# A change to a kernel

A Trainium2 kernel in Tile. Each change is traced through the code before it is run; then its result is given, and at the end why.

## The inputs

From the reference program:

~~~python
D_MODEL = 1024
BATCH = 1
SEQ = 512
DEPTH = 2
N_MEM = 256
HEAD_DIM = 64
N_MEM_HEADS = 4
MEM_WIDTH = N_MEM_HEADS * HEAD_DIM
CONV_WIDTH = D_MODEL - MEM_WIDTH
CONV_K = 3
N_Q_HEADS = CONV_WIDTH // HEAD_DIM
N_KV_HEADS = 4
GROUP = N_Q_HEADS // N_KV_HEADS
Q_WIDTH = N_Q_HEADS * HEAD_DIM
KV_WIDTH = N_KV_HEADS * HEAD_DIM
A_PROJ = 3 * CONV_WIDTH + MEM_WIDTH
B_PROJ = Q_WIDTH + MEM_WIDTH
WINDOW = 128
BLOCK = 128
REL_BUCKETS = 32
REL_MAX_DIST = 128
D_FF = ((8 * D_MODEL + 3 * 256 - 1) // (3 * 256)) * 256
N_A = DEPTH // 2
N_B = DEPTH - N_A
EPS = 1e-5
kernel_name = 'yoco_shortconv_swa_sink_hybrid'
_drawn_inputs = setup_inputs
def setup_inputs(seed: int = 0) -> dict:
    key = jax.random.key(seed)
    ks = jax.random.split(key, 20)
    def nrm(k, shape, scale):
        return jax.random.normal(k, shape, jnp.float32) * scale
    def gain(k, shape):
        return 1.0 + nrm(k, shape, 0.05)
    return {
        'x': nrm(ks[0], (BATCH, SEQ, D_MODEL), 1.0),
        'mem': nrm(ks[1], (BATCH, N_MEM, D_MODEL), 1.0),
        'norm_mix': gain(ks[2], (DEPTH, D_MODEL)),
        'norm_ffn': gain(ks[3], (DEPTH, D_MODEL)),
        'a_w_in': nrm(ks[4], (N_A, D_MODEL, A_PROJ), D_MODEL ** -0.5),
        'a_conv_w': nrm(ks[5], (N_A, CONV_K, CONV_WIDTH), CONV_K ** -0.5),
        'a_w_out': nrm(ks[6], (N_A, CONV_WIDTH + MEM_WIDTH, D_MODEL), (CONV_WIDTH + MEM_WIDTH) ** -0.5),
        'kv_norm': gain(ks[7], (D_MODEL,)),
        'w_kv': nrm(ks[8], (D_MODEL, 2 * KV_WIDTH), D_MODEL ** -0.5),
        'b_w_q': nrm(ks[9], (N_B, D_MODEL, B_PROJ), D_MODEL ** -0.5),
        'b_sinks': nrm(ks[10], (N_B, N_Q_HEADS), 0.5),
        'b_w_out': nrm(ks[11], (N_B, Q_WIDTH + MEM_WIDTH, D_MODEL), (Q_WIDTH + MEM_WIDTH) ** -0.5),
        'rel_bias': nrm(ks[12], (REL_BUCKETS, N_Q_HEADS), 0.5),
        'mem_norm': gain(ks[13], (D_MODEL,)),
        'w_mem_kv': nrm(ks[14], (DEPTH, D_MODEL, 2 * MEM_WIDTH), D_MODEL ** -0.5),
        'w_gate': nrm(ks[15], (DEPTH, D_MODEL, D_FF), D_MODEL ** -0.5),
        'w_up': nrm(ks[16], (DEPTH, D_MODEL, D_FF), D_MODEL ** -0.5),
        'w_down': nrm(ks[17], (DEPTH, D_FF, D_MODEL), D_FF ** -0.5),
        'final_norm': gain(ks[18], (D_MODEL,)),
    }
def setup_inputs(seed=0):
    import zlib
    import numpy as np
    out = dict(_drawn_inputs(seed))
    spreads = {}
    factors = {'kv_norm': 6.881, 'b_sinks': 8.0, 'mem_norm': 8.0}
    for name, (base, spread) in spreads.items():
        noise = np.random.default_rng([zlib.crc32(name.encode()), seed]).standard_normal(out[name].shape)
        drawn = base * np.exp(spread * noise) if base else spread * noise
        out[name] = __import__('jax').numpy.asarray(drawn.astype(out[name].dtype))
    for name, factor in factors.items():
        out[name] = (out[name] * factor).astype(out[name].dtype)
    return out
~~~

## The kernel

This version passes the check below.

~~~python
import math
from contextlib import ExitStack
import concourse.bass as bass
import concourse.tile as tile
from concourse import mybir
from concourse.masks import make_identity
from concourse._compat import with_exitstack
F32 = mybir.dt.float32
FR = mybir.dt.float32r
AF = mybir.ActivationFunctionType
ALU = mybir.AluOpType
AX = mybir.AxisListType
P = 128
D = 1024
S = 512
KD = D // P
N_MEM = 256
HD = 64
N_MEM_HEADS = 4
N_Q_HEADS = 12
N_KV_HEADS = 4
GROUP = N_Q_HEADS // N_KV_HEADS
CONV_WIDTH = 768
NCH = CONV_WIDTH // P
CONV_K = 3
WINDOW = 128
REL_BUCKETS = 32
REL_MAX_DIST = 128
D_FF = 2816
KF = D_FF // P
EPS = 1e-5
SCALE = HD ** -0.5
BIG = -1.0e30
NB = S // P
ORDER_A = (0, 1, 2, 6, 3, 7, 4, 5)
ORDER_B = (6, 7, 0, 1, 2, 3, 4, 5)
HEAD_STEPS, QUERY_STEPS, SOFTMAX_STEPS, SPLIT_STEPS = 2, 3, 7, 3
AHEAD = 2
WARM = 7
G_MIX0, G_MIX1, G_FFN0, G_FFN1, G_KV, G_MEM, G_FIN = (8 * i for i in range(7))
C_CONV = 56
C_SINK = C_CONV + NCH * CONV_K
N_SMALL = C_SINK + N_Q_HEADS
@with_exitstack
def yoco_kernel(ctx: ExitStack, tc: tile.TileContext, io: dict):
    nc = tc.nc
    const = ctx.enter_context(tc.tile_pool(name="const", bufs=1))
    slots = ctx.enter_context(tc.tile_pool(name="slots", bufs=6))
    wraw = ctx.enter_context(tc.tile_pool(name="wraw", bufs=2))
    wspl = ctx.enter_context(tc.tile_pool(name="wspl", bufs=3))
    tmp = ctx.enter_context(tc.tile_pool(name="tmp", bufs=3))
    psum = ctx.enter_context(tc.tile_pool(name="psum", bufs=8, space=bass.MemoryType.PSUM))
    def slot(name, dt=F32, n=S):
        t = slots.tile([P, S], dt, tag="s", name=name)
        return t if n == S else t[:, :n]
    def wide(name, dt=FR):
        return slots.tile([P, 2, S], dt, tag="d", name=name, bufs=31)
    def probs(name):
        t = slots.tile([P, 2, S], F32, tag="p", name=name, bufs=3)
        return t.rearrange("p a (b j) -> p (a b) j", j=256)
    def pair_of(name):
        t = wide(name)
        return t[:, 0, :], t[:, 1, :]
    def ps(name):
        return psum.tile([P, 512], F32, tag="ps", name=name)
    def mm3(out, w, x, first, last):
        nc.tensor.matmul(out, lhsT=w[0], rhs=x[0], start=first, stop=False)
        nc.tensor.matmul(out, lhsT=w[0], rhs=x[1], start=False, stop=False)
        nc.tensor.matmul(out, lhsT=w[1], rhs=x[0], start=False, stop=last)
    def split(src, hi, lo):
        nc.scalar.copy(out=hi, in_=src)
        nc.vector.tensor_tensor(out=lo, in0=src, in1=hi.bitcast(F32), op=ALU.subtract)
    def scaled_split(src, g, hi, lo):
        nc.scalar.activation(hi, src, AF.Copy, scale=g)
        nc.vector.scalar_tensor_tensor(out=lo, in0=src, scalar=g, in1=hi.bitcast(F32),
                                       op0=ALU.mult, op1=ALU.subtract)
        return hi, lo
    small = const.tile([P, N_SMALL], F32, name="small")
    nc.scalar.dma_start(out=small, in_=io["small"])
    ident = const.tile([P, P], F32, name="ident")
    make_identity(nc, ident)
    ones = const.tile([P, P], F32, name="ones")
    nc.vector.memset(ones, 1.0)
    mhalf = const.tile([P, 4], F32, name="mhalf")
    nc.vector.memset(mhalf, -0.5)
    loaded = const.tile([P, 1], F32, name="loaded")
    nc.scalar.activation(loaded, ones[:, 0:1], AF.Square)
    warm = ps("warm")
    for i in range(WARM):
        nc.tensor.matmul(warm[:, :P], lhsT=ones, rhs=ones, start=True, stop=True)
    def gain(c, k):
        return small[:, c + k:c + k + 1]
    def weight_order():
        def mem_kv(i):
            yield from (io["w_mem_k"][i, m] for m in range(2))
            yield from (io["w_mem_v"][i, c] for c in range(2))
        def out(w0, w1):
            yield from (w0[k] for k in range(4))
            yield from (w1[m] for m in range(4))
        def ffn(i):
            for f in range(KF):
                yield io["w_gate"][i, f]
                yield io["w_up"][i, f]
            for m in range(KD):
                for c in range(0, KF, 8):
                    yield io["w_down"][i, m][:, c * P:min(c + 8, KF) * P]
        yield from (io["a_w0"][k] for k in range(KD))
        yield from (io["a_w_in"][2 + i] for i in range(3))
        yield from (io["a_w_in"][5 + i] for i in range(3))
        yield from mem_kv(0)
        yield from (io["a_w_in"][i] for i in (0, 1, 8, 9, 10))
        yield from mem_kv(1)
        yield from (io["a_w_in"][i] for i in (11, 12, 13))
        yield from out(io["a_w_out0"], io["a_w_out"])
        yield from ffn(0)
        yield from (io["b_w_q"][NCH + m] for m in range(2))
        yield from (io["w_k"][m] for m in range(2))
        yield from (io["w_v"][c] for c in range(2))
        yield from (io["b_w_q"][m] for m in range(NCH))
        yield from out(io["b_w_out0"], io["b_w_out"])
        yield from ffn(1)
    def weight_stream():
        def load(n, src):
            w = src.shape[-1]
            raw = wraw.tile([P, D], F32, tag="raw", name=f"raw{n}")[:, :w]
            hi = wspl.tile([P, D], FR, tag="whi", name=f"whi{n}")[:, :w]
            lo = wspl.tile([P, D], FR, tag="wlo", name=f"wlo{n}")[:, :w]
            if n == 0:
                for c in range(0, w, 256):
                    nc.sync.dma_start(out=raw[:, c:c + 256], in_=src[:, c:c + 256])
                    split(raw[:, c:c + 256], hi[:, c:c + 256], lo[:, c:c + 256])
                return hi, lo
            nc.sync.dma_start(out=raw, in_=src)
            split(raw, hi, lo)
            return hi, lo
        ready = []
        for n, src in enumerate(weight_order()):
            ready.append(load(n, src))
            if len(ready) > AHEAD:
                yield ready.pop(0)
        yield from ready
    weights = weight_stream()
    def cols(w, k, n=P):
        return tuple(t[:, k * n:(k + 1) * n] for t in w)
    class Background:
        def __init__(self):
            self.now, self.items, self.heads, self.n, self.next_head = 0, [], [], 0, 0
        def after(self, steps, fn):
            self.n += 1
            self.items.append((self.now + steps, self.n, fn))
            self.items.sort(key=lambda i: i[:2])
        def tick(self):
            self.now += 1
            while self.items and self.items[0][0] <= self.now:
                self.items.pop(0)[2]()
            if self.heads and self.now >= max(self.next_head, self.heads[0][0]):
                self.next_head = max(self.next_head + HEAD_STEPS, self.now + HEAD_STEPS - 0.5)
                self.heads.pop(0)[1]()
        def until(self, done):
            while not done():
                self.tick()
    bg = Background()
    x = [const.tile([P, S], F32, name=f"x{k}") for k in range(KD)]
    class Norm:
        def __init__(self, name, n=S, split_last=False):
            self.name, self.n, self.ready, self.split_last = name, n, 0, split_last
            self.acc = tmp.tile([P, n], F32, tag=f"sqacc{n}", name=f"sqa_{name}", bufs=1)
            self.row = tmp.tile([P, n], F32, tag=f"rb{n}", name=f"rb_{name}", bufs=1)
            self.col = const.tile([P, 4], F32, name=f"rcol_{name}")
            self.parts, self.row_psum = {}, {}
        def add(self, src, k, t0=0, t1=None):
            t1 = self.n if t1 is None else t1
            if k == 0:
                nc.scalar.activation(self.acc, src, AF.Square)
                return
            sq = slot(f"sq_{self.name}{k}_{t0}", F32, t1 - t0)
            nc.scalar.activation(sq, src, AF.Square)
            if k < KD - 1 or not self.split_last:
                nc.gpsimd.tensor_tensor(out=self.acc, in0=self.acc, in1=sq, op=ALU.add)
            if k == KD - 1:
                self.parts[t0] = (sq, t1)
        def column(self, t0=0):
            sq, t1 = self.parts[t0]
            nt, name = (t1 - t0) // P, f"{self.name}{t0}"
            pss = ps(f"ss_{name}")
            for t in range(nt):
                parts = (self.acc[:, t0:t1], sq) if self.split_last else (self.acc[:, t0:t1],)
                for i, a in enumerate(parts):
                    nc.tensor.matmul(pss[:, t:t + 1], lhsT=a[:, t * P:(t + 1) * P], rhs=ones[:, 0:1],
                                     start=i == 0, stop=i == len(parts) - 1)
            r = self.col[:, t0 // P:t1 // P]
            nc.vector.tensor_scalar(out=r, in0=pss[:, :nt], scalar1=1.0 / D, scalar2=EPS,
                                    op0=ALU.mult, op1=ALU.add)
            self.last = nc.gpsimd.tensor_tensor(out=r, in0=r, in1=mhalf[:, :nt], op=ALU.pow).ins
        def finish(self, t0=0, copied=True):
            t1 = self.parts[t0][1]
            pb = ps(f"rb_{self.name}{t0}")[:, :t1 - t0]
            for t in range(t0, t1, P):
                nc.tensor.transpose(out=pb[:, t - t0:t - t0 + P], in_=self.col[:, t // P:t // P + 1].broadcast_to([P, P]),
                                    identity=ident)
            self.row_psum[t0] = pb
            if copied:
                nc.scalar.copy(out=self.row[:, t0:t1], in_=pb)
            self.ready = t1
        def later(self, first, second, t0=0):
            bg.after(first, lambda: self.column(t0))
            bg.after(second, lambda: self.finish(t0))
    def project(xg, name, nk=KD):
        acc = ps(f"p_{name}")
        for k in range(nk):
            if k % 8 == 0:
                w = next(weights)
            mm3(acc, cols(w, k % 8), xg[k], k == 0, k == nk - 1)
            if k % 2 == 1:
                bg.tick()
        return acc
    def times_r(acc, norm, name, scale=None):
        bg.until(lambda: norm.ready == S)
        t = slot(name)
        if scale is None:
            nc.vector.tensor_tensor(out=t, in0=acc, in1=norm.row, op=ALU.mult)
        else:
            nc.vector.scalar_tensor_tensor(out=t, in0=acc, scalar=scale, in1=norm.row, op0=ALU.mult, op1=ALU.mult)
        return t
    def stack_k(src, dst, n, off):
        for e in range(2):
            s_ = src[e * HD:(e + 1) * HD]
            d = dst[e]
            own = slice(e * HD, (e + 1) * HD)
            oth = slice((1 - e) * HD, (2 - e) * HD)
            nc.scalar.copy(out=d[own, 0, off:off + n], in_=s_)
            nc.scalar.copy(out=d[oth, 0, off:off + n], in_=s_)
            hi = d[own, 0, off:off + n].bitcast(F32)
            nc.vector.tensor_tensor(out=d[own, 1, off:off + n], in0=s_, in1=hi, op=ALU.subtract)
            nc.vector.tensor_tensor(out=d[oth, 1, off:off + n], in0=s_, in1=hi, op=ALU.subtract)
    def stack_q(t, name):
        out = pair_of(name)
        for e in range(2):
            q = out[e]
            own = slice(e * HD, (e + 1) * HD)
            oth = slice((1 - e) * HD, (2 - e) * HD)
            nc.scalar.copy(out=q[own], in_=t[own])
            nc.vector.tensor_tensor(out=q[oth], in0=t[own], in1=q[own].bitcast(F32), op=ALU.subtract)
        return out
    def stack_v(src, dst):
        vv = dst.rearrange("p (h two d) -> p h two d", two=2, d=HD)
        sv = src.rearrange("p (h d) -> p h d", d=HD)
        nc.scalar.copy(out=vv[:, :, 0, :], in_=sv)
        nc.vector.tensor_tensor(out=vv[:, :, 1, :], in0=sv, in1=vv[:, :, 0, :].bitcast(F32), op=ALU.subtract)
    def small_tile(name):
        return tmp.tile([P, NB], F32, tag=name.split("_")[0], name=name)
    def transposed(p, name, parts):
        out = []
        for c, part in enumerate(parts):
            n = len(part) * P
            pt = ps(f"pt_{name}_{c}")
            for i, piece in enumerate(part):
                nc.tensor.transpose(out=pt[:, i * P:(i + 1) * P], in_=piece, identity=ident)
            hi, lo = pair_of(f"pt_{name}_{c}")
            split(pt[:, :n], hi[:, :n], lo[:, :n])
            out.append((hi, lo))
        return out
    def gather(pv, pair, e, name):
        lo = slot(f"avlo_{name}")[:HD]
        nc.scalar.copy(out=lo, in_=pv[HD:P])
        nc.vector.tensor_tensor(out=pair[e * HD:(e + 1) * HD], in0=pv[0:HD], in1=lo, op=ALU.add)
    ycat = [None] * KD
    def finish_pair(k, pair, name):
        hi, lo = pair_of(f"yp_{name}")
        split(pair, hi, lo)
        ycat[k] = (hi, lo)
    def add_pair(k, head, name):
        state = {}
        def start(e):
            if e == 0:
                state["pair"] = slot(f"y_{name}")
            s2 = head(e, state["pair"])
            def second():
                s3 = s2()
                def third():
                    s3()
                    if e == 1:
                        finish_pair(k, state["pair"], name)
                bg.after(SPLIT_STEPS, third)
            bg.after(SOFTMAX_STEPS, second)
        bg.heads += [(bg.now + QUERY_STEPS, lambda e=e: start(e)) for e in range(2)]
    def mem_head(q, kst, vst, h, norm, pair, e, name):
        p = probs(f"pm_{name}")
        mx, neg, den, rs = (small_tile(f"{t}_{name}") for t in ("mx", "neg", "den", "rs"))
        lgs = []
        for c in range(2):
            lg = ps(f"lg_{name}_{c}")
            for b in range(2):
                qb = q[:, (2 * c + b) * P:(2 * c + b + 1) * P]
                for z in range(2):
                    nc.tensor.matmul(lg[:, b * 256:(b + 1) * 256], lhsT=qb, rhs=kst[:, z, :N_MEM],
                                     start=z == 0, stop=z == 1)
            lv = lg.rearrange("p (b j) -> p b j", j=256)
            lgs.append(lv)
            nc.vector.tensor_reduce(out=mx[:, 2 * c:2 * c + 2], in_=lv, axis=AX.X, op=ALU.max)
        nc.vector.tensor_scalar(out=rs, in0=norm.col, scalar1=SCALE, scalar2=None, op0=ALU.mult)
        nc.vector.scalar_tensor_tensor(out=neg, in0=mx, scalar=-1.0, in1=rs, op0=ALU.mult, op1=ALU.mult)
        for b in range(NB):
            nc.scalar.activation(p[:, b, :], lgs[b // 2][:, b % 2, :], AF.Exp, bias=neg[:, b:b + 1],
                                 scale=rs[:, b:b + 1], accum_out=den[:, b:b + 1])
        nc.vector.reciprocal(out=den, in_=den)
        nc.gpsimd.tensor_tensor(out=p, in0=p, in1=den.unsqueeze(2).broadcast_to([P, NB, 256]), op=ALU.mult)
        def second():
            pt = transposed(p, name, [[p[:, b, c * P:(c + 1) * P] for b in range(NB)] for c in range(2)])
            def third():
                pv = ps(f"pv_{name}")
                for c in range(2):
                    v = vst[c][:, h * P:(h + 1) * P]
                    for z in range(2):
                        nc.tensor.matmul(pv, lhsT=v, rhs=pt[c][z], start=c == 0 and z == 0, stop=c == 1 and z == 1)
                gather(pv, pair, e, name)
            return third
        return second
    memn = []
    nM = Norm("m", N_MEM)
    def mem_load():
        raws = []
        for c in range(2):
            m = wide(f"mem{c}", F32).rearrange("p a b -> p (a b)")
            nc.sync.dma_start(out=m, in_=io["memT"][c])
            raws += [m[:, k * N_MEM:(k + 1) * N_MEM] for k in range(4)]
        for k in range(KD):
            nM.add(raws[k], k)
        return raws
    def mem_scale():
        nM.finish()
        for k in range(KD):
            nc.vector.tensor_tensor(out=raws[k], in0=raws[k], in1=nM.row, op=ALU.mult)
            if k % 2 == 0:
                both = wide(f"memn{k}")
            part = both[:, k % 2, :]
            memn.append(scaled_split(raws[k], gain(G_MEM, k), part[:, :N_MEM], part[:, N_MEM:]))
    def mem_kv(i):
        kst = []
        for m in range(2):
            both = wide(f"mk{i}_{m}").rearrange("p a (z n) -> p a z n", z=2)
            kst += [both[:, e] for e in range(2)]
            w = next(weights)
            acc = ps(f"mk{i}_{m}")
            for k in range(KD):
                mm3(acc[:, :N_MEM], cols(w, k), memn[k], k == 0, k == KD - 1)
                if k == 3:
                    bg.tick()
            stack_k(acc[:, :N_MEM], kst[2 * m:2 * m + 2], N_MEM, 0)
            bg.tick()
        acc = [ps(f"mv{i}_{t}") for t in range(2)]
        for c in range(2):
            w = next(weights)
            for k in range(4):
                for t in range(2):
                    xk = tuple(q[:, t * P:(t + 1) * P] for q in memn[4 * c + k])
                    mm3(acc[t][:, :256], xk, cols(w, k, 256), c == 0 and k == 0, c == 1 and k == 3)
                if k % 2:
                    bg.tick()
        vst = pair_of(f"mvs{i}")
        for t in range(2):
            stack_v(acc[t][:, :256], vst[t])
        return kst, vst
    def add_mem_pair(q, kv, m, norm, name):
        def head(e, pair):
            h = 2 * m + e
            return mem_head(q[e], kv[0][h], kv[1], h, norm, pair, e, f"{name}{h}")
        add_pair(NCH + m, head, f"{name}_{m}")
    def conv(j, block):
        u = times_r(block(0), nA, f"u{j}")
        b = times_r(block(1), nA, f"b{j}")
        c = times_r(block(2), nA, f"c{j}")
        nc.gpsimd.tensor_tensor(out=u, in0=c, in1=u, op=ALU.mult)
        cw = C_CONV + j * CONV_K
        nc.scalar.activation(c, u, AF.Copy, scale=small[:, cw + 2:cw + 3])
        for i in (1, 2):
            nc.vector.scalar_tensor_tensor(out=c[:, i:], in0=u[:, :S - i], scalar=small[:, cw + 2 - i:cw + 3 - i],
                                           in1=c[:, i:], op0=ALU.mult, op1=ALU.add)
        nc.gpsimd.tensor_tensor(out=b, in0=b, in1=c, op=ALU.mult)
        hi, lo = pair_of(f"yc{j}")
        split(b, hi, lo)
        ycat[j] = (hi, lo)
    def channels(j):
        conv(j, lambda i: project(xg, f"cv{j}_{i}"))
    xg = []
    nA = Norm("a")
    first = [ps(f"first{m}") for m in range(6)]
    for k in range(KD):
        nc.sync.dma_start(out=x[k], in_=io["xT"][k])
        hi, lo = pair_of(f"xa_{k}")
        if k == 0:
            nc.vector.tensor_scalar(out=hi, in0=x[k], scalar1=gain(G_MIX0, k), scalar2=None, op0=ALU.mult)
            nc.vector.scalar_tensor_tensor(out=lo, in0=x[k], scalar=gain(G_MIX0, k), in1=hi.bitcast(F32),
                                           op0=ALU.mult, op1=ALU.subtract)
        else:
            scaled_split(x[k], gain(G_MIX0, k), hi, lo)
        xg.append((hi, lo))
        w = next(weights)
        for m in range(6):
            mm3(first[m], cols(w, m), xg[k], k == 0, k == KD - 1)
        nA.add(x[k], k)
    nA.later(2, 6)
    raws = mem_load()
    first_c2 = project(xg, "cv2_0")
    bg.until(lambda: nA.ready == S)
    for j in range(2):
        conv(j, lambda i: first[3 * j + i])
    bg.after(2, nM.column)
    bg.after(6, mem_scale)
    conv(2, lambda i: project(xg, f"cv2_{i}") if i else first_c2)
    channels(3)
    kv = mem_kv(0)
    for m in range(2):
        add_mem_pair(stack_q(project(xg, f"qa{m}"), f"qa{m}"), kv, m, nA, "ma")
    channels(4)
    mkv1 = mem_kv(1)
    channels(5)
    def residual(m, acc, norm, g, name):
        nc.vector.tensor_tensor(out=x[m], in0=acc, in1=x[m], op=ALU.add)
        xs = scaled_split(x[m], gain(g, m), *pair_of(f"{name}_{m}"))
        norm.add(x[m], m)
        return xs
    def out_proj(order, norm, g, name):
        acc = [ps(f"{name}{m}") for m in range(4)]
        for k in range(KD):
            if k % 2 == 0:
                w = next(weights)
            bg.until(lambda: ycat[order[k]] is not None)
            for m in range(4):
                mm3(acc[m], cols(w, 4 * (k % 2) + m), ycat[order[k]], k == 0, k == KD - 1)
                if m % 2:
                    bg.tick()
        xg = [residual(m, acc[m], norm, g, f"x{name}") for m in range(4)]
        y = [ycat[k] for k in order]
        for m in range(4, KD):
            xg.append(residual(m, project(y, f"{name}{m}"), norm, g, f"x{name}"))
        norm.later(4, 8)
        return xg
    def ffn_up(i, xg, norm):
        h = []
        for f in range(KF):
            pg = project(xg, f"g{i}_{f}")
            if f == 0:
                pu = project(xg, f"u{i}_{f}")
            t = times_r(pg, norm, f"fg{i}_{f}")
            nc.scalar.activation(t, t, AF.Silu)
            if f > 0:
                pu = project(xg, f"u{i}_{f}")
            u = times_r(pu, norm, f"fu{i}_{f}")
            nc.gpsimd.tensor_tensor(out=u, in0=t, in1=u, op=ALU.mult)
            hi, lo = pair_of(f"h{i}_{f}")
            split(u, hi, lo)
            h.append((hi, lo))
        return h
    def ffn_down(i, h, norm, g):
        return [residual(m, project(h, f"d{i}_{m}", KF), norm, g, f"xd{i}") for m in range(KD)]
    nF = Norm("fa")
    xg = out_proj(ORDER_A, nF, G_FFN0, "oa")
    h = ffn_up(0, xg, nF)
    nB = Norm("b")
    xg = ffn_down(0, h, nB, G_MIX1)
    nB.later(3, 6)
    xkv = []
    for k in range(KD):
        bg.after(1 + k, lambda k=k: xkv.append(scaled_split(x[k], gain(G_KV, k), *pair_of(f"xkv_{k}"))))
    NR = 383
    onehot = slots.tile([P, 256], F32, tag="bias", name="onehot", bufs=2)[:REL_BUCKETS, :WINDOW]
    nc.scalar.dma_start(out=onehot, in_=io["onehot"])
    rel = const.tile([REL_BUCKETS, N_Q_HEADS], F32, name="rel")
    nc.scalar.dma_start(out=rel, in_=io["rel_bias"])
    pr = ps("prel")
    nc.tensor.matmul(pr[:N_Q_HEADS, :WINDOW], lhsT=rel, rhs=onehot, start=True, stop=True)
    relv = const.tile([N_Q_HEADS, NR + 1], F32, name="relv")
    nc.gpsimd.memset(relv, BIG)
    nc.vector.tensor_copy(out=relv[:, P:P + WINDOW], in_=pr[:N_Q_HEADS, :WINDOW])
    drel = tc.dram_tile([N_Q_HEADS, NR + 1], F32, name="drel")
    nc.scalar.dma_start(out=drel, in_=relv)
    PITCH = N_Q_HEADS * (NR + 1)
    drep = tc.dram_tile([P, PITCH], F32, name="drep")
    nc.scalar.dma_start(out=drep, in_=drel.rearrange("h n -> (h n)").unsqueeze(0).broadcast_to([P, PITCH]))
    def bias_tile(h):
        t = slots.tile([P, 256], F32, tag="bias", name=f"bias{h}", bufs=2)
        src = bass.AP(tensor=drep.tensor, offset=drep.offset + h * (NR + 1) + P - 1, ap=[[PITCH - 1, P], [1, 256]])
        nc.scalar.dma_start(out=t, in_=src)
        return t
    ycat[:] = [None] * KD
    for m in range(2):
        add_mem_pair(stack_q(project(xg, f"qmb{m}"), f"qmb{m}"), mkv1, m, nB, "mb")
    bg.until(lambda: len(xkv) == KD)
    kst, vst = [], []
    def keys(m):
        kst.extend(wide(f"k_{2 * m + e}") for e in range(2))
        t = times_r(project(xkv, f"k{m}"), nB, f"kf{m}")
        stack_k(t, kst[2 * m:], S, 0)
    def values():
        acc = [ps(f"v{t}") for t in range(NB)]
        for c in range(2):
            w = next(weights)
            for k in range(4):
                for t in range(NB):
                    xk = tuple(q[:, t * P:(t + 1) * P] for q in xkv[4 * c + k])
                    mm3(acc[t][:, :256], xk, cols(w, k, 256), c == 0 and k == 0, c == 1 and k == 3)
                if (c, k) != (1, 3):
                    bg.tick()
        vst.extend(t for c in range(2) for t in pair_of(f"vs{c}"))
        for t in range(NB):
            f = slot(f"vf{t}", F32, 256)
            nc.scalar.activation(f, acc[t][:, :256], AF.Copy, scale=nB.col[:, t:t + 1])
            stack_v(f, vst[t])
        bg.tick()
    def swa_head(q, h, pair, e):
        g = h // GROUP
        bias = bias_tile(h)
        sink = small[:, C_SINK + h:C_SINK + h + 1]
        p = probs(f"ps_{h}")
        mx, neg, den, es = (small_tile(f"{t}_s{h}") for t in ("mx", "neg", "den", "es"))
        lgs = [ps(f"lgs_{h}_{c}").rearrange("p (b j) -> p b j", j=256) for c in range(2)]
        first = lambda n: P if n == 0 else 0
        for n in range(NB):
            j0 = first(n)
            for z in range(2):
                nc.tensor.matmul(lgs[n // 2][:, n % 2, j0:], lhsT=q[:, n * P:(n + 1) * P],
                                 rhs=kst[g][:, z, (n - 1) * P + j0:(n + 1) * P], start=z == 0, stop=z == 1)
        for n in range(NB):
            j0 = first(n)
            nc.vector.tensor_tensor_reduce(out=p[:, n, j0:], in0=lgs[n // 2][:, n % 2, j0:], in1=bias[:, j0:], scale=1.0,
                                           scalar=sink, op0=ALU.add, op1=ALU.max, accum_out=mx[:, n:n + 1])
        nc.vector.tensor_scalar(out=neg, in0=mx, scalar1=-1.0, scalar2=None, op0=ALU.mult)
        for b in range(NB):
            own = p[:, b, P if b == 0 else 0:]
            nc.scalar.activation(own, own, AF.Exp, bias=neg[:, b:b + 1], accum_out=den[:, b:b + 1])
        nc.scalar.activation(es, neg, AF.Exp, bias=sink)
        nc.vector.tensor_tensor(out=den, in0=den, in1=es, op=ALU.add)
        nc.vector.reciprocal(out=den, in_=den)
        nc.gpsimd.tensor_tensor(out=p[:, 0, P:], in0=p[:, 0, P:], in1=den[:, 0:1].broadcast_to([P, P]), op=ALU.mult)
        nc.gpsimd.tensor_tensor(out=p[:, 1:, :], in0=p[:, 1:, :],
                                in1=den[:, 1:].unsqueeze(2).broadcast_to([P, NB - 1, 256]), op=ALU.mult)
        def second():
            pieces = [[p[:, j, P:]] + ([p[:, j + 1, :P]] if j + 1 < NB else []) for j in range(NB)]
            pt = transposed(p, f"s{h}", [pieces[0] + pieces[1], pieces[2] + pieces[3]])
            def third():
                pv = ps(f"pvs_{h}")
                for i, (j, z) in enumerate(((0, 0), (0, 1), (2, 0), (2, 1), (1, 0), (1, 1), (3, 0), (3, 1))):
                    n = min(2, NB - j) * P
                    nc.tensor.matmul(pv[:, j * P:j * P + n], lhsT=vst[j][:, g * P:(g + 1) * P],
                                     rhs=pt[j // 2][z][:, (j % 2) * 256:(j % 2) * 256 + n], start=i == 0, stop=i == 7)
                gather(pv, pair, e, f"s{h}")
            return third
        return second
    def add_swa_pair(m, q):
        add_pair(m, lambda e, pair: swa_head(q[e], 2 * m + e, pair, e), f"s_{m}")
    for m in range(2):
        keys(m)
    values()
    for m in range(NCH):
        add_swa_pair(m, stack_q(times_r(project(xg, f"qb{m}"), nB, f"qf{m}", SCALE), f"qb{m}"))
    nF = Norm("fb")
    xg = out_proj(ORDER_B, nF, G_FFN1, "ob")
    h = ffn_up(1, xg, nF)
    nE = Norm("e", split_last=True)
    for m in range(KD - 1):
        acc = project(h, f"d1_{m}", KF)
        nc.vector.tensor_tensor(out=x[m], in0=acc, in1=x[m], op=ALU.add)
        nE.add(x[m], m)
    m, H = KD - 1, S // 2
    def output(t0, c):
        o = wide(f"o{c}_{t0}", F32).rearrange("p a (b j) -> p (a b) j", j=H)
        for i in range(4):
            k = 4 * c + i
            nc.vector.scalar_tensor_tensor(out=o[:, i], in0=x[k][:, t0:t0 + H], scalar=gain(G_FIN, k),
                                           in1=nE.row_psum[t0], op0=ALU.mult, op1=ALU.mult)
            if i % 2:
                nc.sync.dma_start(out=io["out"][k - 1:k + 1, :, t0:t0 + H].rearrange("k p t -> p k t"),
                                  in_=o[:, i - 1:i + 1])
    def behind(ins, fn, *args):
        with tc.issue_after(ins):
            fn(*args)
    acc = {t0: ps(f"d1_{m}_{t0}")[:, :H] for t0 in (0, H)}
    w = {0: next(weights)}
    def half(c, t0):
        for k in range(8 * c, min(8 * c + 8, KF)):
            mm3(acc[t0], cols(w[c], k % 8), tuple(a[:, t0:t0 + H] for a in h[k]), k == 0, k == KF - 1)
    def close(t0):
        nc.vector.tensor_tensor(out=x[m][:, t0:t0 + H], in0=acc[t0], in1=x[m][:, t0:t0 + H], op=ALU.add)
        nE.add(x[m][:, t0:t0 + H], m, t0, t0 + H)
        bg.after(1, lambda: nE.column(t0))
        bg.after(2, lambda: nE.finish(t0, copied=False))
        bg.after(2, lambda: output(t0, 0))
        bg.after(4, lambda: behind(nE.last, output, t0, 1))
    half(0, 0)
    half(0, H)
    w.update({c: next(weights) for c in (1, 2)})
    half(1, 0)
    half(2, 0)
    close(0)
    half(1, H)
    bg.tick()
    half(2, H)
    bg.tick()
    close(H)
    bg.until(lambda: not bg.items)
def _layout(inp):
    import numpy as np
    def blocks(w):
        k, m = w.shape
        return np.ascontiguousarray(w.reshape(k // P, P, m // P, P).transpose(2, 1, 0, 3).reshape(m // P, P, k))
    def rows(w, halves=2):
        k, m = w.shape
        return np.ascontiguousarray(
            w.reshape(halves, k // P // halves, P, m).transpose(0, 2, 1, 3).reshape(halves, P, k // P // halves * m))
    def out_blocks(w, order):
        w = w.reshape(KD, P, D)[list(order)]
        w0 = w[:, :, :D // 2].reshape(KD // 2, 2, P, D // 2).transpose(0, 2, 1, 3).reshape(KD // 2, P, D)
        return np.ascontiguousarray(w0), blocks(w[:, :, D // 2:].reshape(D, D // 2))
    def vec(g):
        return g.reshape(-1, P).T
    a = {n: np.asarray(v) for n, v in inp.items()}
    win = a["a_w_in"][0]
    part = lambda i, j: win[:, i * CONV_WIDTH + j * P:i * CONV_WIDTH + (j + 1) * P]
    first = np.concatenate([part(i, j) for j in range(2) for i in range(3)], axis=1)
    rest = np.concatenate([win[:, 3 * CONV_WIDTH:]] + [part(i, j) for j in range(2, NCH) for i in range(3)], axis=1)
    nm, nf = a["norm_mix"], a["norm_ffn"]
    conv = a["a_conv_w"][0].reshape(CONV_K, NCH, P).transpose(2, 1, 0).reshape(P, NCH * CONV_K)
    small = np.concatenate(
        [vec(g) for g in (nm[0], nm[1], nf[0], nf[1], a["kv_norm"], a["mem_norm"], a["final_norm"])]
        + [conv, np.broadcast_to(a["b_sinks"][0][None], (P, N_Q_HEADS))], axis=1)
    dist = WINDOW - 1 - np.arange(WINDOW)
    big = 16 + (np.log(np.maximum(dist, 1) / 16) / math.log(REL_MAX_DIST / 16) * 16).astype(np.int32)
    bucket = np.where(dist < 16, dist, np.minimum(big, REL_BUCKETS - 1))
    wa, wb = out_blocks(a["a_w_out"][0], ORDER_A), out_blocks(a["b_w_out"][0], ORDER_B)
    wkv, wm = a["w_kv"], a["w_mem_kv"]
    return {
        "xT": np.ascontiguousarray(a["x"][0].T.reshape(KD, P, S)),
        "memT": rows(a["mem"][0].T),
        "small": np.ascontiguousarray(small),
        "onehot": (np.arange(REL_BUCKETS)[:, None] == bucket[None]).astype(np.float32),
        "rel_bias": np.ascontiguousarray(a["rel_bias"]),
        "a_w0": np.ascontiguousarray(first.reshape(KD, P, 768)),
        "a_w_in": blocks(rest),
        "a_w_out0": wa[0],
        "a_w_out": wa[1],
        "b_w_q": blocks(a["b_w_q"][0]),
        "b_w_out0": wb[0],
        "b_w_out": wb[1],
        "w_k": blocks(wkv[:, :256]),
        "w_v": rows(wkv[:, 256:]),
        "w_mem_k": np.stack([blocks(wm[i][:, :256]) for i in range(2)]),
        "w_mem_v": np.stack([rows(wm[i][:, 256:]) for i in range(2)]),
        "w_gate": np.stack([blocks(a["w_gate"][i]) for i in range(2)]),
        "w_up": np.stack([blocks(a["w_up"][i]) for i in range(2)]),
        "w_down": np.stack([blocks(a["w_down"][i]) for i in range(2)]),
    }
def kernel(**inputs):
    import numpy as np
    import concourse.bacc as bacc
    from concourse.bass_utils import run_bass_kernel_spmd
    arrays = _layout(inputs)
    nc = bacc.Bacc("TRN2", target_bir_lowering=False, num_devices=1)
    io = {n: nc.dram_tensor(f"in_{n}", v.shape, mybir.dt.from_np(v.dtype), kind="ExternalInput").ap()
          for n, v in arrays.items()}
    io["out"] = nc.dram_tensor("out_T", (KD, P, S), F32, kind="ExternalOutput").ap()
    with tile.TileContext(nc) as tc:
        yoco_kernel(tc, io)
    r = run_bass_kernel_spmd(nc, [{f"in_{n}": v for n, v in arrays.items()}], core_ids=[0])
    out = np.asarray(r.results[0]["out_T"]).reshape(D, S)
    return np.ascontiguousarray(out.T)[None]
~~~

## The check

Each version is built for the chip and then run in the instruction-level simulator with its race detector on. The run must end, and the outputs must be finite and agree with the reference within bounds. A version can fail by a data race, a semaphore race, a deadlock, NaN or inf, wrong values, a read of memory that it has not written, or a refusal by the build. The simulator fills memory that was never written with NaN and refuses most reads of bytes that still belong to an earlier tile. Tile gives a tile its slot at its first write; tiles of one tag take their slots in the order in which the code first writes them, while other ready work may be reordered; a deadlock over slots is found when the kernel is built.

## Change 1, to the kernel above

~~~diff
--- before.py
+++ after.py
@@ -37,6 +37,9 @@
 HEAD_STEPS, QUERY_STEPS, SOFTMAX_STEPS, SPLIT_STEPS = 2, 3, 7, 3
 AHEAD = 2
 WARM = 7
+NA1 = 5
+NA2 = 6
+X_AFTER = {0: (1,), 1: (2, 3), 2: (4, 5), 3: (6, 7)}
 G_MIX0, G_MIX1, G_FFN0, G_FFN1, G_KV, G_MEM, G_FIN = (8 * i for i in range(7))
 C_CONV = 56
 C_SINK = C_CONV + NCH * CONV_K
@@ -134,11 +137,17 @@
             split(raw, hi, lo)
             return hi, lo
         ready = []
+        load_x(0)
         for n, src in enumerate(weight_order()):
             ready.append(load(n, src))
+            for k in X_AFTER.get(n, ()):
+                load_x(k)
             if len(ready) > AHEAD:
                 yield ready.pop(0)
         yield from ready
+    x = [const.tile([P, S], F32, name=f"x{k}") for k in range(KD)]
+    def load_x(k):
+        nc.sync.dma_start(out=x[k], in_=io["xT"][k])
     weights = weight_stream()
     def cols(w, k, n=P):
         return tuple(t[:, k * n:(k + 1) * n] for t in w)
@@ -160,7 +169,6 @@
             while not done():
                 self.tick()
     bg = Background()
-    x = [const.tile([P, S], F32, name=f"x{k}") for k in range(KD)]
     class Norm:
         def __init__(self, name, n=S, split_last=False):
             self.name, self.n, self.ready, self.split_last = name, n, 0, split_last
@@ -386,7 +394,7 @@
     nA = Norm("a")
     first = [ps(f"first{m}") for m in range(6)]
     for k in range(KD):
-        nc.sync.dma_start(out=x[k], in_=io["xT"][k])
+        w = next(weights)
         hi, lo = pair_of(f"xa_{k}")
         if k == 0:
             nc.vector.tensor_scalar(out=hi, in0=x[k], scalar1=gain(G_MIX0, k), scalar2=None, op0=ALU.mult)
@@ -395,14 +403,17 @@
         else:
             scaled_split(x[k], gain(G_MIX0, k), hi, lo)
         xg.append((hi, lo))
-        w = next(weights)
         for m in range(6):
             mm3(first[m], cols(w, m), xg[k], k == 0, k == KD - 1)
-        nA.add(x[k], k)
-    nA.later(2, 6)
+        if k == 0:
+            for i in range(KD):
+                nA.add(x[i], i)
+        if k == NA1:
+            nA.column()
+        if k == NA2:
+            nA.finish()
     raws = mem_load()
     first_c2 = project(xg, "cv2_0")
-    bg.until(lambda: nA.ready == S)
     for j in range(2):
         conv(j, lambda i: first[3 * j + i])
     bg.after(2, nM.column)
~~~

### Trace

1. The diff, hunk by hunk.
 - Constants: `NA1 = 5`, `NA2 = 6`, `X_AFTER = {0: (1,), 1: (2, 3), 2: (4, 5), 3: (6, 7)}`.
 - `weight_stream`: calls `load_x(0)` before the loop, and `load_x(k)` after `load(n, src)` for n in 0..3. The `x` list (const pool, 8 tiles of [128, 512] F32) moves above `weights = weight_stream()`, and `load_x` is defined there.
 - The old `x` line after `bg` goes.
 - First loop: the x DMA goes, and `w = next(weights)` moves to the top of the trip.
 - `nA.add` for all k moves into trip k == 0; `nA.column()` runs at k == 5 and `nA.finish()` at k == 6; `nA.later(2, 6)` goes.
 - `bg.until(lambda: nA.ready == S)` goes.

2. Names. `weight_stream` is a generator function, so its body runs at the first `next(weights)`, in the first loop. By then `x` and `load_x` are bound in the enclosing function, since both lines precede `weights = weight_stream()`. Apart from `load_x`, `x` is used in no line between its new and old place. The tile names x0..x7 are unchanged, and each const tile has its own tag by name. This closes.

3. Who writes x[k] before the first read? Trip k = 0: `next(weights)` runs `load_x(0)`, `load(0)`, `load_x(1)`; ready has 1 entry, and 1 > 2 is false. n = 1: `load(1)`, `load_x(2)`, `load_x(3)`; ready 2. n = 2: `load(2)`, `load_x(4)`, `load_x(5)`; ready 3 > 2, so it yields weight 0. At this point x0..x5 are written in program order. x6 and x7 are written only when n = 3 is loaded, which is at the second `next(weights)`, in trip k = 1.

4. In trip k == 0 the new lines are:
 `for i in range(KD): nA.add(x[i], i)`.
 That reads x[0] to x[7]. For i = 6, `nc.scalar.activation(sq, src, AF.Square)` takes x[6] as input. Question: has any traced instruction written x6 by then? `X_AFTER[3]` is `(6, 7)`, and n = 3 has not been reached: the generator is suspended at its yield after n = 2. The order of calls is `next(weights)` (n = 0, 1, 2), split of x[0], 18 matmuls, then adds 0..7. Nothing between those adds and the yield resumes the generator: `nA.add` calls no `bg.tick` and no `next`. So x6 and x7 are read before they are written in program order.

5. Does `if len(ready) > AHEAD` really stop there? AHEAD = 2 in the constants, unaltered. After n = 0 the length is 1, after n = 1 it is 2, and after n = 2 it is 3, so the yield comes with n = 2. The `for k in X_AFTER.get(n, ())` line runs before the test, thus x4 and x5 are in and x6 and x7 are not. The count stands.

6. What follows from the early read? Dependencies are tracked from access history as instructions are traced; the later DMA into x6 becomes a write after a read, not a producer. The tile gets its slot at its first write, and at the read of x6 there has been none. x6 is a const tile with a tag of its own, so no earlier contents belong to it. Either the build stumbles over a tile with no slot, or the simulator refuses or reads NaN fill. A release or slot wait could also appear as a cycle: the Square on ScalarE needs a slot that only a later DMA allots. That DMA would be ordered after the Square by the write-after-read edge.

7. Which of those is first? The printed lines do not include the builder's treatment of an unwritten tile's read. The check names a read of memory that was never written as its own failure, and this is that event exactly. The deadlock reading requires the scheduler to make the read wait for an allocation, which no printed line shows.

8. The remaining places. Adds at i = 1..5 read x written by DMAs already traced, so they wait properly. `nA.acc` is written by Square at k == 0 and accumulated on GpSimd; `sq` slots come from tag "s" with 6 buffers, each used by one Square and one add, and the last is held by `parts`, though `column` with `split_last` False does not read it. Nothing there blocks.

9. `nA.column()` at k == 5 takes PSUM through `ps`. Tag "ps" has 8 banks: `warm` used one with no readers afterwards, `first` holds six, and `ss_a0` takes the eighth. `rb_a0` at k == 6 is the ninth first write. It takes the slot of `warm`, the oldest, whose last matmul is long traced. Then `first_c2` takes the next free one, that of `ss_a0`, released after the `tensor_scalar` that reads it. `first` banks stay live until conv(0). This fits the eight: six plus two.

10. `finish` copies `pb` into `row` with `nc.scalar.copy` and sets `self.ready = 512`. `times_r` then finds `norm.ready == S` at once, so the removed `bg.until` leaves no unready path. Removed ticks only alter when other items run, and none is queued at that point. `nM` items are queued later: `bg.after(2, nM.column)` and `bg.after(6, mem_scale)`, and `memn` is filled by that `mem_scale`. From there, `conv(2)` gives 8 ticks (two projects with 4 each) before `mem_kv`, and 6 are needed, so `memn` is full. That place holds.

11. Weighing. The read of x6 and x7 in trip 0 before `load_x(6)` and `load_x(7)` are issued in trip 1 is certain on every schedule, since it is fixed by the order of tracing. The Squares would sum bytes nobody has put there. The expected outcome is a refused read of memory that was never written, with a slot deadlock the nearest alternative and NaN after it.

Verdict before the run: it reads memory that it has not written, or goes out of bounds (chance of passing: 3 in 100).

### Result

The version read memory that it had not written, or went out of bounds.

~~~text
RuntimeError: Attempt to read data for sbuf tensor x6_100 (id: 17) accessed memory that's uninitialized
~~~

## Trying a fix

Step 4 found this fault: the message's `x6_100` is tile `x6`, read by the Square in trip 0 before `load_x(6)`; `x7` would follow. The sums must follow the second `next(weights)`, so trip 1 is their earliest place with `X_AFTER` kept as written.

~~~diff
--- before.py
+++ after.py
@@ -406,5 +406,5 @@
         for m in range(6):
             mm3(first[m], cols(w, m), xg[k], k == 0, k == KD - 1)
-        if k == 0:
+        if k == 1:
             for i in range(KD):
                 nA.add(x[i], i)
~~~

The second `next(weights)` loads n = 3 and then issues `load_x(6)` and `load_x(7)`, so all eight tiles are written before the adds of trip 1. The sum is still traced well before `nA.column()` at k == 5. The count of tiles is unchanged, and load 3 waits only on trip 0's matmuls. What remains is a fault hidden until now in the earlier `column` and `finish`, where PSUM is full; `ss_a0` and `rb_a0` fit in the two spare banks. Chance of passing: 90 in 100.

The patched version passed the check.

The pass confirms that the sums read loaded tiles in trip 1; the patched version was not run on a chip. The patch cures the fault, giving up the place of all eight sums in trip 0. "The sums must follow" is too wide: only adds 6 and 7 must. "Waits only on trip 0's matmuls" is false: with `wraw` at `bufs=2`, load 3 also waits for weight 1's split. Listing 6 and 7 under n = 2 in `X_AFTER` is another place.

## Why change 1 failed

The rule comes from code and message: a tile must be written in program order before an instruction such as this Square reads it. A DMA traced after the read is ordered behind it as a write after a read. Before the change, each trip issued its own x DMA first and called `nA.add(x[k], k)` last.

A chip would be harmed too (not run): the Square would take old SBUF bytes into the norm's sum.

The trace in hindsight. The forecast was right, by the true cause. Steps 3 to 5 decided it, and their counts stand.

Steps 6 and 7 left open how the build treats a tile read before its first write. The result settles it: the build finished and the simulator refused the read, so neither a slot deadlock nor NaN came first.

The patched version leaves `bg.until` out and keeps the new `nA.column()` and `nA.finish()` calls, which supports step 10. It also keeps `first_c2` ahead of the `conv` loop, so its pass supports step 9's finding that the eight banks suffice; it does not show which slot each tile took.

To carry over. When loads move into a generator that runs a fixed number of items ahead, count which ones have been issued at its first yield, and check that no loop reads past them before the next `next` call.
